# A change to a kernel

A Trainium2 kernel in Tile for eight cores. Each change is traced through the code before it is run; then its result is given, and at the end why.

## The inputs

From the reference program:

~~~python
D_MODEL = 1024
BATCH = 1
SEQ = 1024
DEPTH = 2
N_META = 16
BLOCK_Q = 128
N_A_LAYERS = DEPTH // 2
N_B_LAYERS = DEPTH - N_A_LAYERS
SB_HEADS = 16
SB_HEAD_DIM = D_MODEL // SB_HEADS
DIFF_HEADS = 8
DIFF_QK_DIM = D_MODEL // DIFF_HEADS // 2
DIFF_V_DIM = 2 * DIFF_QK_DIM
ROPE_DIM = DIFF_QK_DIM // 4
ROPE_THETA = 500000.0
D_FF = 4 * D_MODEL
EPS = 1e-6
kernel_name = "yoco_stickbreak_diffattn_hybrid"
_drawn_inputs = setup_float32
def setup_float32(seed: int = 0) -> dict:
    key = jax.random.key(0)
    ks = jax.random.split(key, 20)
    nrm = jax.random.normal
    f32 = jnp.float32
    def w(k, shape, fan_in):
        return nrm(k, shape, f32) * fan_in ** -0.5
    def gain(k, shape):
        return 1.0 + 0.05 * nrm(k, shape, f32)
    return {
        "x": nrm(ks[0], (BATCH, SEQ, D_MODEL), f32),
        "meta_tokens": nrm(ks[1], (N_META, D_MODEL), f32),
        "a_norm_g": gain(ks[2], (N_A_LAYERS, D_MODEL)),
        "a_w_qkv": w(ks[3], (N_A_LAYERS, D_MODEL, 3 * D_MODEL), D_MODEL),
        "a_w_o": w(ks[4], (N_A_LAYERS, D_MODEL, D_MODEL), D_MODEL),
        "kv_norm_g": gain(ks[5], (D_MODEL,)),
        "kv_w": w(ks[6], (D_MODEL, DIFF_HEADS * (2 * DIFF_QK_DIM + DIFF_V_DIM)), D_MODEL),
        "kv_k_norm_g": gain(ks[7], (2, DIFF_QK_DIM)),
        "b_norm_g": gain(ks[8], (N_B_LAYERS, D_MODEL)),
        "b_w_q": w(ks[9], (N_B_LAYERS, D_MODEL, DIFF_HEADS * 2 * DIFF_QK_DIM), D_MODEL),
        "b_q_norm_g": gain(ks[10], (N_B_LAYERS, 2, DIFF_QK_DIM)),
        "b_lambda": 0.1 * nrm(ks[11], (N_B_LAYERS, 4, DIFF_QK_DIM), f32),
        "b_subln_g": gain(ks[12], (N_B_LAYERS, DIFF_V_DIM)),
        "b_w_o": w(ks[13], (N_B_LAYERS, DIFF_HEADS * DIFF_V_DIM, D_MODEL), DIFF_HEADS * DIFF_V_DIM),
        "mlp_norm_g": gain(ks[14], (DEPTH, D_MODEL)),
        "mlp_w_in": w(ks[15], (DEPTH, D_MODEL, D_FF), D_MODEL),
        "mlp_w_out": w(ks[16], (DEPTH, D_FF, D_MODEL), D_FF),
    }
def setup_float32(seed=0):
    import zlib
    import numpy as np
    out = dict(_drawn_inputs(seed))
    spreads = {}
    factors = {'kv_k_norm_g': 5.485, 'b_norm_g': 6.253, 'b_q_norm_g': 4.932, 'b_subln_g': 3.261}
    for name, (base, spread) in spreads.items():
        noise = np.random.default_rng([zlib.crc32(name.encode()), seed]).standard_normal(out[name].shape)
        drawn = base * np.exp(spread * noise) if base else spread * noise
        out[name] = __import__('jax').numpy.asarray(drawn.astype(out[name].dtype))
    for name, factor in factors.items():
        out[name] = (out[name] * factor).astype(out[name].dtype)
    return out
def setup_inputs():
    return {k: jnp.asarray(v).astype(jnp.bfloat16) for k, v in setup_float32(0).items()}
~~~

## The kernel

This version passes the check below. Parts that the changes do not touch are left out, as marked.

~~~python
import math
from contextlib import ExitStack
import numpy as np
import ml_dtypes
import concourse.bass as bass
from concourse import mybir
D = 1024
NM = 16
LAM_INIT = 0.8 - 0.6 * math.exp(-0.3)
EPS = 1e-6
CORES = ("core_a", "core_b", "hbm")
GROUPS = [list(range(8))]
STARTS = [0, 272, 528, 784]
SIZES = [272, 256, 256, 256]
# ... lines 15 to 23 left out
def _consts():
# ... lines 25 to 34 left out
    half = 8
# ... lines 36 to 60 left out
def kernel(tc, ins, outs):
    nc = tc.nc
    F32, F16, BF = mybir.dt.float32, mybir.dt.float16, mybir.dt.bfloat16
    ACT = mybir.ActivationFunctionType
    ALU = mybir.AluOpType
    AX = mybir.AxisListType
    out = outs[0]
    x = ins["x"]
# ... lines 69 to 75 stand in the diff
        ps = st.enter_context(tc.psum_pool(name="ps", bufs=2))
        ET = mybir.EngineType
        st.enter_context(tc.manual_schedule(engines={ET.PE, ET.Activation, ET.DVE, ET.SP}))
        cur = ["x"]
        def T(pe, fn, act=0.0, dve=0.0, par=False, serial=False, sig=None, lat=0.0, deps=()):
            return dict(pe=pe, fn=fn, act=act, dve=dve, par=par, serial=serial, sig=sig, lat=lat, deps=list(deps))
        def bank(shape, dt, nm):
            return ps.tile(shape, dt, name=nm + "_" + cur[0], tag="mm", bufs=3)
        def mm_psum():
            return bank([128, 512], F32, "mm")
        nc.scalar.preload_act_table_set("natural_log_exp_and_others")
        cf = wp.tile([128, f16np.shape[1]], F16, name="cf")
        cb = wp.tile([128, b16np.shape[1]], BF, name="cb")
        NF = 7 * 128
        idf, tri, nones, triM, nM0, nM1, rot = (cf[:, 128 * j : 128 * j + 128] for j in range(7))
        cos, sin = cf[:, NF : NF + 1040], cf[:, NF + 1040 : NF + 2080]
        idb, maskA, maskM, maskB, on1024, on128, blk = (cb[:, 128 * j : 128 * j + 128] for j in range(7))
        scr = nc.dram_tensor("scr", [8, 16], F16)
        n_pace = [0]
        def pace(ap):
            nc.sync.dma_start(out=scr[n_pace[0] : n_pace[0] + 1, :], in_=ap)
            n_pace[0] += 1
        def gvec(ap, n, name):
            t = wp.tile([128, n], BF, name=name + "b")
            with nc.allow_non_contiguous_dma("gain"):
                nc.sync.dma_start(out=t[:], in_=ap)
# ... lines 102 to 114 stand in the diff
            load_w3(wqkv, j, ins["a_w_qkv"][0, :, bass.ds(pid * 128 + 1024 * j, 128)])
        nc.sync.dma_start(out=cb[:], in_=cb_d[:, :])
        wo, win, wout = [], [], []
        for l in range(2):
            wo.append(wp.tile([128, D], BF, name="wo%d" % l))
            win.append(wp.tile([128, 8, 512], BF, name="win%d" % l))
            wout.append(wp.tile([128, 4, D], BF, name="wout%d" % l))
        def load_win(l):
            for q in range(4):
                nc.sync.dma_start(
                    out=win[l][:, 2 * q : 2 * q + 2],
# ... lines 126 to 137 left out
        yTs = {}
# ... lines 139 to 141 left out
        def perm(ap, r=34):
            v = ap.rearrange("p (R r) -> p R r", r=r)
            return v[:, :, 0:2], v[:, :, 2:r]
        def stage0():
# ... lines 146 to 160 left out
            pt = bank([128, 8, 128], F16, "pt")
# ... lines 162 to 165 left out
            ys = [sp.tile([128, 8, RS[c]], F16, name="y%d" % c, tag="y%d" % c, bufs=1) for c in range(4)]
            yt = [sp.tile([128, 8, 8, RS[c]], F16, name="yT%d" % c, tag="yT%d" % c, bufs=1) for c in range(4)]
            gab = ga[:].unsqueeze(2)
            for c in range(4):
                m = 2 if c == 0 else 0
                nc.vector.tensor_tensor(ys[c][:, :, m:], pt[:, :, 32 * c : 32 * c + 32], gab.broadcast_to([128, 8, 32]), ALU.mult)
                if c == 0:
                    nc.vector.tensor_tensor(ys[0][:, :, 0:2], ptm[:], gab.broadcast_to([128, 8, 2]), ALU.mult)
                with tc.collective(replica_groups=GROUPS, shared_outs=[yt[c][:]], sems=1, stream="c%d" % c) as cc:
                    (recv,) = cc.sems
                    inc = cc.remote_dma_broadcast_einops(yt[c][:], ys[c][:], remote_sem=recv, repeat="R p c r -> S p c R r")
                    cc.wait_inc(recv, inc, acquire=[yt[c][:]])
                yTs[c] = yt[c][:].rearrange("p c R r -> p c (R r)")
            pace(ys[3][0:1, 0, 0:16])
        def stage0b():
            cur[0] = "stage0b"
            pt = bank([128, 8, 128], BF, "pth")
            pm = bank([128, 8, 2], BF, "ptmh")
            for d in range(8):
                nc.tensor.transpose(pm[:, d, :], mr[:, 128 * d : 128 * d + 128], idb[:2, :2])
                nc.tensor.transpose(pt[:, d, :], xr[:, 128 * d : 128 * d + 128], idb)
            nc.vector.tensor_copy(hA[:, :, 0:2], pm[:])
            nc.vector.tensor_copy(hA[:, :, 2:130], pt[:])
        qT = wp.tile([128, 1040], F16, name="qT")
        kP = wp.tile([128, 2, 1040], F16, name="kP")
        vP = wp.tile([128, 9, 256], F16, name="vP")
# ... lines 192 to 203 stand in the diff
            if c:
                o = KT[t][0] - STARTS[c]
                return yTs[c][:, d, o : o + 128]
            return yP[0][:, d, KT[t][0] : KT[t][0] + KT[t][1]]
        yP = [None]
        def in_order():
            yP[0] = sp.tile([128, 8, 272], F16, name="yP", tag="yP", bufs=1)
            v = yTs[0].rearrange("p c (R r) -> p c R r", r=34)
            nc.vector.tensor_copy(yP[0][:, :, 0:16].rearrange("p c (R r) -> p c R r", R=8), v[:, :, :, 0:2])
            nc.vector.tensor_copy(yP[0][:, :, 16:272].rearrange("p c (R r) -> p c R r", R=8), v[:, :, :, 2:34])
# ... lines 214 to 224 stand in the diff
                return [(0, 16, m), (16, 256, xx)]
            def dst(ap, src):
                return ap if c else ap.rearrange("p (R r) -> p R r", R=8)
            def fq():
                cur[0] = "qkvA_%d" % c
                for o, w, src in proj(0):
                    nc.vector.tensor_scalar(dst(qT[:, o : o + w], src), src, 0.125, None, ALU.mult)
            def fk():
                cur[0] = "qkvA_%d" % c
                for o, w, src in proj(1):
                    nc.vector.tensor_copy(dst(kP[0:64, 0, o : o + w], src), src[0:64])
                    nc.vector.tensor_copy(dst(kP[64:128, 1, o : o + w], src), src[64:128])
                if c == 0:
                    for hh in range(2):
                        nc.vector.tensor_copy(kM[:, 32 * hh : 32 * hh + 16], kP[:, hh, 0:16])
            def fv(t):
                def f():
                    cur[0] = "qkvA_%d" % c
                    pv = mm_psum()
                    if t == 0:
                        for hh in range(2):
                            nc.vector.tensor_copy(
                                xM[:, :, 32 * hh : 32 * hh + 16].rearrange("p c (R r) -> p c R r", r=2),
                                yTs[0].rearrange("p c (R r) -> p c R r", r=34)[:, :, :, 0:2],
                            )
                        for d in range(8):
                            nc.tensor.matmul(pv[:48, :128], xM[:, d, :], wqkv[:, 2, d], start=d == 0, stop=d == 7)
                        for hh in range(2):
                            nc.vector.tensor_copy(
                                vM[32 * hh : 32 * hh + 16, 64 * hh : 64 * hh + 64],
                                pv[32 * hh : 32 * hh + 16, 64 * hh : 64 * hh + 64],
                            )
                        return
                    for d in range(8):
                        nc.tensor.matmul(pv[:, :128], vcols(c, d, t), wqkv[:, 2, d], start=d == 0, stop=d == 7)
                    nc.vector.tensor_copy(
                        vP[:, t, :].rearrange("p (a b) -> p a b", b=64)[:, 0:4:3, :],
# ... lines 262 to 269 stand in the diff
                L.append(T(0.57, fv(t), dve=0.25))
            return L
        items = []
        for c in range(4):
            for t in range(CT[c][-1], -1, -1):
                items.append((c, t))
# ... lines 276 to 278 left out
        def a1(i):
            c, t = items[i]
            cur[0] = "attnA_%d" % c
            P, n = STARTS[c], SIZES[c]
            kp, kn = KT[t]
            S = ps.tile([128, 512], F32, name="S_" + cur[0], tag="S", bufs=4)
            if t == 0:
                nc.tensor.matmul(S[:, :n], kM[:], qT[:, P : P + n], start=True, stop=True, skip_group_check=True)
                if c == 0:
                    nc.tensor.matmul(S[:, :16], idb, maskM[:, :16], start=False, stop=True, skip_group_check=True)
                v = dict(S=S, lo=0, w=n, S2=S[:, :n], dims=1)
            else:
                lo = max(kp - P, 0)
                w = n - lo
                for hh in range(2):
                    o = hh * w
                    nc.tensor.matmul(S[:, o : o + w], kP[:, hh, kp : kp + 128], qT[:, P + lo : P + n], start=hh == 0, stop=True, skip_group_check=True)
# ... lines 296 to 306 left out
        def a_ln(i):
# ... lines 308 to 310 left out
            s = sp.tile([128, 512], F16, name="spt", tag="spt", bufs=4)
            nc.vector.tensor_tensor(s[:, :m], v["S2"], v["e"][:, :m], ALU.max)
            v["sp"] = s
        def a3(i):
            c, t = items[i]
            cur[0] = "attnA_%d" % c
            v = st_[i]
            S, w, lo, s = v["S"], v["w"], v["lo"], v["sp"]
            n = SIZES[c]
            a, alo = acc_cur.get(c, (None, None))
            if t == 0:
                nc.tensor.matmul(S[:, :n], triM, s[:, :n], start=False, stop=True, skip_group_check=True)
                aw = n - alo
                for hh in range(2):
                    nc.tensor.matmul(S[:, alo:n], (nM0, nM1)[hh], a[:, hh * aw : hh * aw + aw], start=False, stop=True, skip_group_check=True)
            else:
                nc.tensor.matmul(S[:, : 2 * w], tri, s[:, : 2 * w], start=False, stop=True, skip_group_check=True)
                if a is not None:
                    aw = n - alo
                    S3 = S[:, : 2 * w].rearrange("p (h w) -> p h w", h=2)
                    nc.tensor.matmul(
                        S3[:, :, alo - lo : w], nones, a[:, : 2 * aw].rearrange("p (h w) -> p h w", h=2),
                        start=False, stop=True, skip_group_check=True,
                    )
                    na = sp.tile([128, 512], F16, name="na", tag="na", bufs=3)
# ... lines 336 to 342 stand in the diff
                    acc_cur[c] = (na, lo)
                else:
                    acc_cur[c] = (s, lo)
            wT = sp.tile([128, 512], F16, name="wT", tag="wT", bufs=3)
            nc.scalar.activation(wT[:, : v["m"]], v["S2"], ACT.Exp)
            v["wT"] = wT
        def a4(i):
            c, t = items[i]
            cur[0] = "attnA_%d" % c
            v = st_.pop(i)
            n, w, lo = SIZES[c], v["w"], v["lo"]
            first = t == CT[c][-1]
            if first:
                v_o = ps.tile([128, 512], F32, name="o_" + cur[0], tag="acc", bufs=1)
                oTs["ps"] = v_o
            acc_o = oTs["ps"]
            if t == 0:
                nc.tensor.matmul(acc_o[:, :n], vM[:], v["wT"][:, :n], start=False, stop=True, skip_group_check=True)
                oT = sp.tile([128, 272], F16, name="oT", tag="oT", bufs=2)
                if c:
                    nc.vector.tensor_copy(oT[:, :n], acc_o[:, :n])
                else:
                    m, xx = perm(oT[:])
                    nc.vector.tensor_copy(m, acc_o[:, 0:16].rearrange("p (R r) -> p R r", R=8))
                    nc.vector.tensor_copy(xx, acc_o[:, 16:272].rearrange("p (R r) -> p R r", R=8))
# ... lines 368 to 374 left out
        NI = len(items)
        def a_iter(i):
            def fn():
                if 0 <= i + 3 < NI:
                    a1(i + 3)
                if 0 <= i + 2 < NI:
                    a_exp(i + 2)
                if 0 <= i + 1 < NI:
                    a_ln(i + 1)
                if 0 <= i < NI:
                    a3(i)
                if 0 <= i - 1 < NI:
                    a4(i - 1)
            def cols(k):
                if not 0 <= k < NI:
                    return 0
                c, t = items[k]
                return SIZES[c] * (1 if t == 0 else 2) - (2 * max(KT[t][0] - STARTS[c], 0) if t else 0)
            pe = (cols(i + 3) + 2 * cols(i) + cols(i - 1)) / 1950.0
            act = sum(cols(i + k) / 1200.0 + 0.07 for k in (0, 1, 2))
            k = min(max(i + 3, 0), NI - 1)
            sig = None
            if 0 <= i - 1 < NI and items[i - 1][1] == 0:
                sig = "oT0_%d" % items[i - 1][0]
            return T(pe, fn, act=act, dve=act * 0.9, par=True, deps=["qkvA%d" % items[k][0]], sig=sig, lat=0.3)
        evac_i = [0]
        def evac_rs(dst, src):
            evac_i[0] += 1
            if evac_i[0] % 2:
                nc.scalar.copy(dst, src)
            else:
                nc.vector.tensor_copy(dst, src)
# ... lines 407 to 410 left out
        def reduce_scatter(c, rsrc, r):
            rdst = sp.tile([128, 8 * r], F16, name="rdst%d" % c, tag="rdst%d" % c, bufs=1)
            with tc.collective(replica_groups=GROUPS, shared_outs=[rdst[:]], shared_ins=[rsrc[:]], sems=1, stream="c%d" % c) as cc:
                (recv,) = cc.sems
                inc = cc.remote_dma_broadcast_einops(
                    rdst[:], rsrc[:], remote_sem=recv, reduce="R p S f -> S p f", op=ALU.add
                )
                cc.wait_inc(recv, inc, acquire=[rdst[:]], acquire_for_writing=[rsrc[:]])
            return rdst
        def norm_gather(c, l, g, name):
            r = rows(c, l)
            def fn():
                cur[0] = "norm" + name
                rdst = rd.pop(c)
                h = hview(c, l)
                y = sp.tile([128, 8, r], F16, name="y%d" % c, tag="y%d" % c, bufs=1)
                yT = sp.tile([128, 8, 8, r], F16, name="yT%d" % c, tag="yT%d" % c, bufs=1)
                with tc.collective(replica_groups=GROUPS, shared_outs=[yT[:]], sems=1, stream="c%d" % c) as cc:
                    nc.vector.tensor_tensor(h, h, rdst[:].rearrange("p (c r) -> p c r", c=8), ALU.add)
                    sq = sp.tile([128, 8, 34], BF, name="sq", tag="sq")
                    nc.scalar.activation(sq[:, :, :r], h, ACT.Square)
                    if g is not None:
                        hg = sp.tile([128, 8, 34], F32, name="hg", tag="hg")
                        nc.vector.tensor_tensor(hg[:, :, :r], h, g().unsqueeze(2).broadcast_to([128, 8, r]), ALU.mult)
                    pm = mm_psum()
                    for d in range(8):
                        nc.tensor.matmul(pm[:, :r], on1024, sq[:, d, :r], start=d == 0, stop=d == 7)
                    lnv = sp.tile([128, 34], F32, name="lnr", tag="lnr")
                    nc.scalar.activation(lnv[:, :r], pm[:, :r], ACT.Ln, bias=eps_t[:])
                    rstd = sp.tile([128, 34], F32, name="rstd", tag="rstd")
                    nc.scalar.activation(rstd[:, :r], lnv[:, :r], ACT.Exp, scale=-0.5)
                    src = h if g is None else hg[:, :, :r]
                    nc.vector.tensor_tensor(y[:], src, rstd[:, :r].unsqueeze(1).broadcast_to([128, 8, r]), ALU.mult)
                    (recv,) = cc.sems
                    inc = cc.remote_dma_broadcast_einops(yT[:], y[:], remote_sem=recv, repeat="R p c r -> S p c R r")
                    cc.wait_inc(recv, inc, acquire=[yT[:]])
                yTs[c] = yT[:].rearrange("p c R r -> p c (R r)")
            return [T(0.5, fn, sig="y" + name, lat=4.5)]
        def out_tiles(c, l, name, cost, mm, extra=None):
            r = rows(c, l)
# ... lines 451 to 471 stand in the diff
            def mm(p, d):
                nc.tensor.matmul(p, wo[l][:, 128 * d : 128 * d + 128], oTs[c][:, :n], start=True, stop=True)
            return out_tiles(c, l, "proj%d_%d" % (l, c), 0.135, mm)
        def mlp(c, l):
# ... lines 476 to 496 stand in the diff
            return L + out_tiles(c, l, "mlp%d_%d" % (l, c), 0.54, mm)
        kB = wp.tile([128, 1040], F16, name="kB")
        vB = wp.tile([128, 9, 128], F16, name="vB")
        qB = wp.tile([128, 2, 1040], F16, name="qB")
        nc.gpsimd.memset(qB[64:128, 0, :], 0.0)
        nc.gpsimd.memset(qB[0:64, 1, :], 0.0)
        WB = {}
# ... lines 504 to 516 stand in the diff
                    parts = [(qg[:, :n], sq[:, :n], p[:, :n])]
                else:
                    m, xx = perm(p[:, :n])
                    parts = [
                        tuple(a[:, lo:hi].rearrange("p (R r) -> p R r", R=8) for a in (qg, sq)) + (v_,)
                        for lo, hi, v_ in ((0, 16, m), (16, 272, xx))
                    ]
                for dq, ds_, src in parts:
                    nc.vector.tensor_scalar(dq, src, g2[:], None, ALU.mult)
                    nc.scalar.activation(ds_, src, ACT.Square)
                v["qg"], v["sq"] = qg, sq
            def f2():
                cur[0] = "qkvB_%d" % c
                qg, sq = v["qg"], v["sq"]
                pr = mm_psum()
                nc.tensor.matmul(pr[:, :n], rot, qg[:, :n], start=True, stop=True)
                pm = mm_psum()
# ... lines 534 to 540 left out
                nc.vector.tensor_tensor(qg[:, :n], qg[:, :n], cos[:, P : P + n], ALU.mult)
                t2 = sp.tile([128, 272], F16, name="t2", tag="t2")
                nc.vector.tensor_tensor(t2[:, :n], pr[:, :n], sin[:, P : P + n], ALU.mult)
                t3 = sp.tile([128, 272], F32, name="t3", tag="t3", bufs=1)
                nc.vector.tensor_tensor(t3[:, :n], qg[:, :n], t2[:, :n], ALU.add)
                if j == 2:
                    for s in range(2):
                        h = slice(64 * s, 64 * s + 64)
# ... lines 549 to 559 stand in the diff
                    kp, kn = KT[t]
                    pv = mm_psum()
                    for d in range(8):
                        nc.tensor.matmul(pv[:kn, :128], vcols(c, d, t), WB["w"][:, 1, d], start=d == 0, stop=d == 7)
# ... lines 564 to 570 stand in the diff
            P, n = STARTS[c], SIZES[c]
            V = {0: {}, 1: {}}
            box = {}
            def b1(u):
                def fn():
                    cur[0] = "attnB_%d" % c
                    v = V[u]
                    t = 2 * c + u
                    qp = 16 + 128 * t
                    nk = 16 + 128 * (t + 1)
                    pieces = []
                    hi = nk
                    while hi > 0:
                        lo = max(0, hi - 512)
                        pieces.append((lo, hi))
                        hi = lo
                    Ssb = sp.tile([128, 2, 1040], F32, name="Ssb", tag="Ssb", bufs=2)
                    mx = sp.tile([128, 2, 4], F32, name="mx", tag="mx")
                    for ip, (lo, hi) in enumerate(pieces):
                        w = hi - lo
                        for s in range(2):
                            S = ps.tile([128, 512], F32, name="S_" + cur[0], tag="S", bufs=4)
                            nc.tensor.matmul(S[:, :w], qB[:, s, qp : qp + 128], kB[:, lo:hi], start=True, stop=True, skip_group_check=True)
                            if ip == 0:
                                nc.tensor.matmul(S[:, w - 128 : w], idb, maskB, start=False, stop=True, skip_group_check=True)
                            nc.vector.tensor_scalar(
                                Ssb[:, s, lo:hi], S[:, :w], 1.0, -3e38, ALU.mult, ALU.max, accum_out=mx[:, s, ip : ip + 1]
                            )
                    nm = sp.tile([128, 2], F32, name="nm", tag="nm")
                    nc.vector.tensor_reduce(nm[:], mx[:, :, : len(pieces)], axis=AX.X, op=ALU.max, negate=True)
                    pt = sp.tile([128, 2, 1040], F16, name="pt16", tag="pt16")
                    ds = sp.tile([128, 2], F32, name="ds", tag="ds")
                    for s in range(2):
                        nc.scalar.activation(pt[:, s, :nk], Ssb[:, s, :nk], ACT.Exp, bias=nm[:, s : s + 1], accum_out=ds[:, s : s + 1])
                    v.update(pt=pt, ds=ds, nk=nk, t=t)
                nk = 16 + 128 * (2 * c + u + 1)
                return T(2 * nk / 1950.0 + 0.1, fn, act=2 * nk / 1200.0 + 0.4, dve=2 * nk / 960.0 + 0.4)
            def b3(u):
                def fn():
                    cur[0] = "attnB_%d" % c
                    v = V[u]
                    pt, ds, nk = v["pt"], v["ds"], v["nk"]
                    rc = sp.tile([128, 2], F32, name="rc", tag="rc")
                    nc.vector.reciprocal(rc[:], ds[:])
                    nc.vector.tensor_tensor(rc[:, 1:2], rc[:, 1:2], nlam[:], ALU.mult)
                    for s in range(2):
                        nc.vector.tensor_scalar(pt[:, s, :nk], pt[:, s, :nk], rc[:, s : s + 1], None, ALU.mult)
                    wq = sp.tile([128, 1040], F16, name="wq", tag="wq")
                    nc.vector.tensor_tensor(wq[:, :nk], pt[:, 0, :nk], pt[:, 1, :nk], ALU.add)
                    v["wq"] = wq
                return T(0, fn, dve=(16 + 128 * (2 * c + u + 1)) / 960.0 + 0.4)
            def b4(u):
                def fn():
                    cur[0] = "attnB_%d" % c
                    v = V[u]
                    t, wq = v["t"], v["wq"]
                    wT = sp.tile([128, 9, 128], F16, name="wTB", tag="wTB")
                    ptr = bank([128, 8, 128], F16, "ptr")
                    for j in range(t + 1):
                        nc.tensor.transpose(ptr[:, j, :], wq[:, 16 + 128 * j : 144 + 128 * j], idf)
                    nc.scalar.copy(wT[:, 1 : t + 2, :], ptr[:, : t + 1, :])
                    ptm = bank([128, 8, 128], F16, "ptm")
                    nc.tensor.transpose(ptm[:16, 0, :], wq[:, 0:16], idf)
                    nc.vector.tensor_copy(wT[:16, 0, :], ptm[:16, 0, :])
                    v["wT"] = wT
                return T(0.07 * (2 * c + u + 2), fn, act=0.11 * (2 * c + u + 2), dve=0.1, serial=True, sig="aB%d" % c if u else None)
            def b5(u):
                def fn():
                    cur[0] = "attnB_%d" % c
                    v = V[u]
                    t, wT = v["t"], v["wT"]
                    if u == 0:
                        box["acc"] = ps.tile([128, 512], F32, name="o_" + cur[0], tag="acc", bufs=1)
                    acc_o = box["acc"]
                    order = list(range(1, t + 2)) + [0]
                    for j in order:
                        kn = KT[j][1]
                        nc.tensor.matmul(
                            acc_o[:, 128 * u : 128 * u + 128], vB[:kn, j, :], wT[:kn, j, :],
                            start=j == 1, stop=j == 0, skip_group_check=True,
                        )
                return T(0.07 * (2 * c + u + 2), fn)
            def b6():
                cur[0] = "attnB_%d" % c
                acc_o = box["acc"]
                sq = sp.tile([128, 256], BF, name="sqo", tag="sqo")
                nc.scalar.activation(sq[:], acc_o[:, :256], ACT.Square)
                pm = mm_psum()
# ... lines 659 to 661 left out
                nc.scalar.activation(lnv[:], lnv[:], ACT.Exp, scale=-0.5)
                oT = sp.tile([128, 272], F16, name="oT", tag="oT", bufs=2)
                nc.vector.scalar_tensor_tensor(oT[:, :256], acc_o[:, :256], gsl[:], lnv[:], ALU.mult, ALU.mult)
                oTs[c] = oT
            return [b1(0), b1(1), b3(0), b4(0), b3(1), b5(0), b4(1), b5(1), T(0.2, b6, act=0.9, dve=0.4, sig="oT1_%d" % c, lat=0.3)]
        def finish(c):
# ... lines 668 to 686 stand in the diff
        def loads0():
            nc.sync.dma_start(out=wo[0][:], in_=ins["a_w_o"][0])
            gm[0] = gvec(ins["mlp_norm_g"][0].rearrange("(c p) -> p c", p=128), 8, "gm0")
            pace(kP[0:1, 0, 0:16])
            load_win(0)
            load_wout(0)
            nc.sync.dma_start(out=cf[:, NF:], in_=cf_d[:, NF:])
            gl["kv"] = gvec(ins["kv_norm_g"].rearrange("(c p) -> p c", p=128), 8, "gkv")
            gl["b"] = gvec(ins["b_norm_g"][0].rearrange("(c p) -> p c", p=128), 8, "gb")
            gl["k2"] = gvec(ins["kv_k_norm_g"].rearrange("s (d o) -> (s d) o", o=1), 1, "gk2")
            gl["q2"] = gvec(ins["b_q_norm_g"][0].rearrange("s (d o) -> (s d) o", o=1), 1, "gq2")
            gl["sub"] = gvec(ins["b_subln_g"][0].rearrange("(d o) -> d o", o=1), 1, "gsub")
            gm[1] = gvec(ins["mlp_norm_g"][1].rearrange("(c p) -> p c", p=128), 8, "gm1")
            gl["lam"] = wp.tile([128, 4, 64], BF, name="lamt")
            nc.sync.dma_start(out=gl["lam"][:], in_=ins["b_lambda"][0:1].broadcast_to([128, 4, 64]))
        def loads1():
            pace(oTs[1][0:1, 0:16])
            w = WB["w"] = wp.tile([128, 3, 8, 128], F16, name="wkv")
            load_w3(w.bitcast(BF) if 0 else w[:].bitcast(BF), 0, ins["kv_w"][:, bass.ds(pid * 128, 128)])
            load_w3(w[:].bitcast(BF), 1, ins["kv_w"][:, bass.ds(pid * 128 + 1024, 128)])
            load_w3(w[:].bitcast(BF), 2, ins["b_w_q"][0])
            nc.sync.dma_start(out=wo[1][:], in_=ins["b_w_o"][0])
# ... lines 709 to 716 stand in the diff
            load_wout(1)
        def lam():
            lpr = wp.tile([128, 2, 64], F32, name="lpr")
            l4 = gl["lam"][:].rearrange("p (a b) d -> p a b d", b=2)
            nc.vector.tensor_tensor(lpr[:], l4[:, :, 0, :], l4[:, :, 1, :], ALU.mult)
            lsm = wp.tile([128, 2], F32, name="lsm")
            nc.vector.tensor_reduce(lsm[:], lpr[:], axis=AX.X, op=ALU.add)
# ... lines 724 to 726 left out
            nc.vector.tensor_scalar(nlam[:], nlam[:], -LAM_INIT, None, ALU.add)
            nc.vector.tensor_scalar(gsl[:], gl["sub"][:], 1.0 - LAM_INIT, None, ALU.mult)
        streams = []
        def add(prio, L, deps=(), sig=None, lat=0.3):
            if sig is not None:
                L[-1]["sig"], L[-1]["lat"] = sig, lat
# ... lines 733 to 758 stand in the diff
        while left:
            best = None
            for s_ in left:
                th = s_["L"][s_["i"]]
                need = th["deps"] + (s_["deps"] if s_["i"] == 0 else [])
# ... lines 764 to 771 left out
            th["fn"]()
# ... lines 773 to 781 left out
            nxt = s_["L"][s_["i"]] if s_["i"] < len(s_["L"]) else None
            s_["ready"] = done + 0.2 if th["par"] or (nxt and nxt["serial"]) else max(e, done - 1.5)
# ... lines 784 to 787 left out
~~~

## The check

Each version is built for the chip and then run in the instruction-level simulator with its race detector on. The run must end, and the outputs must be finite and agree with the reference within bounds. A version can fail by a data race, a semaphore race, a deadlock, NaN or inf, wrong values, a read of memory that it has not written, or a refusal by the build. The simulator fills memory that was never written with NaN and refuses most reads of bytes that still belong to an earlier tile. Tile gives a tile its slot at its first write; tiles of one tag take their slots in the order in which the code first writes them, while other ready work may be reordered; a deadlock over slots is found when the kernel is built.

## Change 1, to the kernel above

~~~diff
--- before.py
+++ after.py
@@ -69,7 +69,6 @@
     f16np, b16np = _consts()
     cf_d = nc.inline_tensor(f16np, name="cf16")
     cb_d = nc.inline_tensor(b16np, name="cb16")
-    fin_d = [nc.dram_tensor("finbuf%d" % c, [256, D], BF) for c in range(4)]
     with ExitStack() as st:
         wp = st.enter_context(tc.sbuf_pool(name="wp", bufs=1))
         sp = st.enter_context(tc.sbuf_pool(name="sp", bufs=2))
@@ -102,13 +101,13 @@
             return t
         def load_w3(dst, j, ap):
             nc.sync.dma_start(out=dst[:, j], in_=ap.rearrange("(c p) f -> p c f", p=128))
+        nc.scalar.dma_start(out=cf[:, 0:NF], in_=cf_d[:, 0:NF])
         xr = wp.tile([128, D], BF, name="xr")
         mr = wp.tile([2, D], BF, name="mr")
         pid = nc.sync.partition_id()
-        for c in range(4):
-            nc.sync.dma_start(out=xr[32 * c : 32 * c + 32, :], in_=x[0, bass.ds(pid * 32 + 256 * c, 32), :])
+        xv = x[0].rearrange("(c q) f -> c q f", c=4)[:, bass.ds(pid * 32, 32), :]
+        nc.sync.dma_start(out=xr[:].rearrange("(c q) f -> c q f", c=4), in_=xv)
         nc.sync.dma_start(out=mr[:], in_=ins["meta_tokens"][bass.ds(pid * 2, 2), :])
-        nc.sync.dma_start(out=cf[:, 0:NF], in_=cf_d[:, 0:NF])
         wqkv = wp.tile([128, 3, 8, 128], BF, name="wqkv", tag="wqkv")
         ga = gvec(ins["a_norm_g"][0].rearrange("(c p) -> p c", p=128), 8, "ga")
         for j in range(3):
@@ -192,12 +191,12 @@
         kM = wp.tile([128, 128], F16, name="kM")
         vM = wp.tile([128, 128], F16, name="vM")
         xM = wp.tile([128, 8, 48], F16, name="xM")
-        nc.gpsimd.memset(kP[64:128, 0, :], 0.0)
-        nc.gpsimd.memset(kP[0:64, 1, :], 0.0)
-        nc.gpsimd.memset(vP[:], 0.0)
-        nc.gpsimd.memset(kM[:], 0.0)
-        nc.gpsimd.memset(vM[:], 0.0)
-        nc.gpsimd.memset(xM[:], 0.0)
+        nc.vector.memset(kP[64:128, 0, :], 0.0)
+        nc.vector.memset(kP[0:64, 1, :], 0.0)
+        nc.vector.memset(vP[:], 0.0)
+        nc.vector.memset(kM[:], 0.0)
+        nc.vector.memset(vM[:], 0.0)
+        nc.vector.memset(xM[:], 0.0)
         KT = [(0, 16)] + [(16 + 128 * i, 128) for i in range(8)]
         CT = [[0, 1, 2], [3, 4], [5, 6], [7, 8]]
         def vcols(c, d, t):
@@ -214,11 +213,19 @@
         def qkvA(c):
             P, n = STARTS[c], SIZES[c]
             L = []
+            PS = {}
+            def half(j):
+                def f():
+                    cur[0] = "qkvA_%d" % c
+                    PS[j] = mm_psum()
+                    for d in range(4):
+                        nc.tensor.matmul(PS[j][:, :n], wqkv[:, j, d], yTs[c][:, d, :], start=d == 0, stop=False)
+                return T(0.57, f)
             def proj(j):
                 xT = yTs[c]
-                p = mm_psum()
-                for d in range(8):
-                    nc.tensor.matmul(p[:, :n], wqkv[:, j, d], xT[:, d, :], start=d == 0, stop=d == 7)
+                p = PS.pop(j)
+                for d in range(4, 8):
+                    nc.tensor.matmul(p[:, :n], wqkv[:, j, d], xT[:, d, :], start=False, stop=d == 7)
                 if c:
                     return [(P, n, p[:, :n])]
                 m, xx = perm(p[:, :n])
@@ -262,8 +269,7 @@
                         pv[:, :128].rearrange("p (a b) -> p a b", b=64),
                     )
                 return f
-            L.append(T(1.15, fq, dve=0.5))
-            L.append(T(1.15, fk, dve=0.8))
+            L += [half(0), T(0.57, fq, dve=0.5), half(1), T(0.57, fk, dve=0.8)]
             if c == 0:
                 L.append(T(0, in_order, dve=0.7))
             for t in CT[c][::-1]:
@@ -336,7 +342,7 @@
                     na3 = na[:, : 2 * w].rearrange("p (h w) -> p h w", h=2)
                     s3 = s[:, : 2 * w].rearrange("p (h w) -> p h w", h=2)
                     if alo > lo:
-                        nc.gpsimd.tensor_copy(na3[:, :, : alo - lo], s3[:, :, : alo - lo])
+                        nc.vector.tensor_copy(na3[:, :, : alo - lo], s3[:, :, : alo - lo])
                     nc.vector.tensor_tensor(
                         na3[:, :, alo - lo :], a[:, : 2 * aw].rearrange("p (h w) -> p h w", h=2), s3[:, :, alo - lo :], ALU.add
                     )
@@ -451,21 +457,39 @@
             n = 8 * r
             per = 2 if n <= 256 else 1
             L = []
+            P2 = {}
             def f(g):
+                def pre():
+                    cur[0] = name
+                    P2[g] = mm_psum()
+                    mm(P2[g][:, :n], g * per)
                 def fn():
                     cur[0] = name
                     if g == 0:
                         rsrcs[c] = sp.tile([128, 8, 8 * r], F16, name="rsrc%d" % c, tag="rsrc%d" % c, bufs=1)
-                    p = mm_psum()
-                    for b in range(per):
-                        mm(p[:, b * n : b * n + n], g * per + b)
+                    if cost < 0.3 or per == 1:
+                        p = mm_psum()
+                        for b in range(per):
+                            mm(p[:, b * n : b * n + n], g * per + b)
+                    else:
+                        p = P2.pop(g)
+                        mm(p[:, n : 2 * n], g * per + 1)
                     dst = rsrcs[c][:].rearrange("p S (c r) -> p c S r", c=8)[:, g * per : g * per + per]
-                    evac_rs(dst, p[:, : per * n].rearrange("p (c S r) -> p c S r", c=per, S=8))
+                    src = p[:, : per * n].rearrange("p (c S r) -> p c S r", c=per, S=8)
+                    if cost < 0.3:
+                        evac_rs(dst, src)
+                    else:
+                        nc.scalar.copy(dst, src)
                     if g == 8 // per - 1:
                         rd[c] = reduce_scatter(c, rsrcs[c], r)
-                return fn
+                return pre, fn
             for g in range(8 // per):
-                L.append(T(cost * per, f(g), act=0.25 * per, dve=0.3 * per, sig="rs_" + name if g == 8 // per - 1 else None, lat=5.0))
+                pre, fn = f(g)
+                k = per
+                if cost >= 0.3 and per == 2:
+                    L.append(T(cost, pre))
+                    k = 1
+                L.append(T(cost * k, fn, act=0.25 * per, dve=0.3 * per * (cost < 0.3), sig="rs_" + name if g == 8 // per - 1 else None, lat=5.0))
             return L
         def proj_o(c, l):
             n = 8 * rows(c, l)
@@ -476,21 +500,28 @@
             n = 8 * rows(c, l)
             L = []
             hids = {}
-            def fin(m):
+            PS = {}
+            def fin0(m):
+                def fn():
+                    cur[0] = "mlp%d_%d" % (l, c)
+                    PS[m] = mm_psum()
+                    for d in range(4):
+                        nc.tensor.matmul(PS[m][:, :n], win[l][:, d, 128 * m : 128 * m + 128], yTs[c][:, d, :], start=d == 0, stop=False)
+                return fn
+            def fin1(m):
                 def fn():
                     cur[0] = "mlp%d_%d" % (l, c)
                     if m == 0:
                         hids[0] = sp.tile([128, 4, 272], F16, name="hid", tag="hid")
-                    hid = hids[0]
-                    p = mm_psum()
-                    for d in range(8):
-                        nc.tensor.matmul(p[:, :n], win[l][:, d, 128 * m : 128 * m + 128], yTs[c][:, d, :], start=d == 0, stop=d == 7)
+                    p = PS.pop(m)
+                    for d in range(4, 8):
+                        nc.tensor.matmul(p[:, :n], win[l][:, d, 128 * m : 128 * m + 128], yTs[c][:, d, :], start=False, stop=d == 7)
                     rl = sp.tile([128, 272], F16, name="rl", tag="rl", bufs=3)
                     nc.scalar.activation(rl[:, :n], p[:, :n], ACT.Relu)
-                    nc.vector.tensor_tensor(hid[:, m, :n], rl[:, :n], rl[:, :n], ALU.mult)
+                    nc.vector.tensor_tensor(hids[0][:, m, :n], rl[:, :n], rl[:, :n], ALU.mult)
                 return fn
             for m in range(4):
-                L.append(T(1.1, fin(m), act=0.3, dve=0.2))
+                L += [T(0.55, fin0(m)), T(0.55, fin1(m), act=0.3, dve=0.2)]
             def mm(p, d):
                 for m in range(4):
                     nc.tensor.matmul(p, wout[l][:, m, 128 * d : 128 * d + 128], hids[0][:, m, :n], start=m == 0, stop=m == 3)
@@ -504,13 +535,19 @@
         def normrope(c, j):
             P, n = (16, 256) if c == 0 and j == 2 else (STARTS[c], SIZES[c])
             v = {}
+            def f0():
+                cur[0] = "qkvB_%d" % c
+                v["p"] = mm_psum()
+                for d in range(4):
+                    rhs = yTs[c][:, d, :] if c or j == 0 else perm(yTs[c][:, d, :])[1]
+                    nc.tensor.matmul(v["p"][:, :n], WB["w"][:, j, d], rhs, start=d == 0, stop=False)
             def f1():
                 cur[0] = "qkvB_%d" % c
                 g2 = gl["q2" if j == 2 else "k2"]
-                p = mm_psum()
-                for d in range(8):
+                p = v["p"]
+                for d in range(4, 8):
                     rhs = yTs[c][:, d, :] if c or j == 0 else perm(yTs[c][:, d, :])[1]
-                    nc.tensor.matmul(p[:, :n], WB["w"][:, j, d], rhs, start=d == 0, stop=d == 7)
+                    nc.tensor.matmul(p[:, :n], WB["w"][:, j, d], rhs, start=False, stop=d == 7)
                 qg = sp.tile([128, 272], F16, name="qg", tag="qg")
                 sq = sp.tile([128, 272], BF, name="sq2", tag="sq2")
                 if c or j:
@@ -549,11 +586,11 @@
                         nc.vector.tensor_tensor(qB[h, s, P : P + n], t3[h, :n], lnv[h, :n], ALU.mult)
                 else:
                     nc.vector.tensor_tensor(kB[:, P : P + n], t3[:, :n], lnv[:, :n], ALU.mult)
-            return T(1.1, f1, act=0.35, dve=0.35), T(0.3, f2, act=0.7, dve=1.0, serial=True)
+            return T(0.55, f0), T(0.55, f1, act=0.35, dve=0.35), T(0.3, f2, act=0.7, dve=1.0, serial=True)
         def qkvB(c):
             P = STARTS[c]
-            k1, k2 = normrope(c, 0)
-            q1, q2 = normrope(c, 2)
+            k0, k1, k2 = normrope(c, 0)
+            q0, q1, q2 = normrope(c, 2)
             def fv(t):
                 def fn():
                     cur[0] = "qkvB_%d" % c
@@ -564,7 +601,7 @@
                     nc.vector.tensor_copy(vB[:kn, t, :], pv[:kn, :128])
                 return T(0.57, fn, dve=0.2)
             vs = [fv(t) for t in CT[c]]
-            return [k1, q1, k2] + ([T(0, in_order, dve=0.7)] if c == 0 else []) + vs[:1] + [q2] + vs[1:]
+            return [k0, k1, q0, q1, k2] + ([T(0, in_order, dve=0.7)] if c == 0 else []) + vs[:1] + [q2] + vs[1:]
         nlam = wp.tile([128, 1], F32, name="nlam")
         gsl = wp.tile([128, 1], F32, name="gsl")
         def attnB(c):
@@ -668,19 +705,22 @@
             def fn():
                 cur[0] = "finish_%d" % c
                 rdst = rd.pop(c)
-                hb = sp.tile([128, 8, 32], BF, name="hb", tag="hb")
-                fd = fin_d[c]
-                with tc.collective(replica_groups=GROUPS, shared_outs=[fd[:, :]], sems=1, stream="c%d" % c) as cc:
+                hb = sp.tile([128, 8, 32], BF, name="hb", tag="hb", bufs=1)
+                fd = sp.tile([128, 8, 256], BF, name="fd", tag="fd", bufs=1)
+                with tc.collective(replica_groups=GROUPS, shared_outs=[fd[:]], sems=1, stream="c%d" % c) as cc:
                     nc.vector.tensor_tensor(hb[:], hview(c, 1), rdst[:].rearrange("p (c r) -> p c r", c=8), ALU.add)
-                    pt = bank([128, 8, 128], BF, "ptf")
-                    for d in range(8):
-                        nc.tensor.transpose(pt[:32, d, :], hb[:, d, :], idb)
-                    fin = sp.tile([32, D], BF, name="fin", tag="fin")
-                    nc.vector.tensor_copy(fin[:], pt[:32].rearrange("p c f -> p (c f)"))
+                    pt = bank([128, 2, 128], BF, "ptf")
+                    for b in range(2):
+                        for a in range(4):
+                            nc.tensor.transpose(pt[32 * a : 32 * a + 32, b, :], hb[:, 2 * a + b, :], idb)
+                    fin = sp.tile([128, 256], BF, name="fin", tag="fin", bufs=1)
+                    nc.vector.tensor_copy(fin[:], pt[:].rearrange("p c f -> p (c f)"))
                     (recv,) = cc.sems
-                    inc = cc.remote_dma_broadcast_einops(fd[:, :], fin[:], remote_sem=recv, repeat="R r f -> S (R r) f")
-                    cc.wait_inc(recv, inc, acquire=[fd[:, :]])
-                nc.sync.dma_start(out=out[0, 256 * c : 256 * c + 256, :], in_=fd[:, :])
+                    inc = cc.remote_dma_broadcast_einops(fd[:], fin[:], remote_sem=recv, repeat="R p f -> S p R f")
+                    cc.wait_inc(recv, inc, acquire=[fd[:]])
+                for a in range(4):
+                    dst = out[0, 256 * c : 256 * c + 256, 256 * a : 256 * a + 256].rearrange("(R r) f -> r R f", R=8)
+                    nc.sync.dma_start(out=dst, in_=fd[32 * a : 32 * a + 32])
             return [T(0.7, fn)]
         gm = [None, None]
         gl = {}
@@ -709,8 +749,8 @@
         def fold(j):
             def fn():
                 w, g = WB["w"], gl["b" if j == 2 else "kv"]
-                nc.gpsimd.tensor_tensor(w[:, j], w[:, j].bitcast(BF), g[:].unsqueeze(2).broadcast_to([128, 8, 128]), ALU.mult)
-            return T(0, fn, sig="wkv" if j == 2 else None)
+                nc.vector.tensor_tensor(w[:, j], w[:, j].bitcast(BF), g[:].unsqueeze(2).broadcast_to([128, 8, 128]), ALU.mult)
+            return T(0, fn, dve=0.7, sig="wkv" if j == 2 else None)
         def loads2():
             pace(oTs[2][0:1, 0:16])
             load_win(1)
@@ -733,26 +773,26 @@
             streams.append(dict(prio=prio, L=L, i=0, ready=0.0, deps=list(deps)))
         stage0()
         for c in range(4):
-            add(10 + c, qkvA(c), ["x%d" % c], sig="qkvA%d" % c)
-        add(20, [a_iter(i) for i in range(-3, NI + 1)])
+            add(10 + c if c else 7, qkvA(c), ["x%d" % c], sig="qkvA%d" % c)
+        add(8, [a_iter(i) for i in range(-3, NI + 1)])
         add(5, [T(0.7, stage0b, dve=1.3, sig="h")], ["qkvA0"])
         add(0, [T(0, loads0, sig="l0")], ["qkvA0"])
         add(0, [T(0, loads1, sig="l1")], ["oT0_1"])
         add(0, [T(0, loads2, sig="l2")], ["oT0_2"])
-        add(1, [fold(0), fold(1), fold(2)], ["l1"], lat=8)
+        add(1, [fold(0), fold(1), fold(2)], ["yb0"])
         add(1, [T(0, lam, sig="lam")], ["oT0_3", "l0"])
         for c in range(4):
             k = "%d" % c
-            add(30 + c, proj_o(c, 0), ["oT0_" + k, "l0"])
-            add(29 + c / 10, norm_gather(c, 0, lambda: gm[0][:], "a" + k), ["rs_proj0_" + k, "h"])
+            add(9, proj_o(c, 0), ["oT0_" + k, "l0"])
+            add(9, norm_gather(c, 0, lambda: gm[0][:], "a" + k), ["rs_proj0_" + k, "h"])
             add(50 + c, mlp(c, 0), ["ya" + k] + ["!rs_mlp0_%d" % (c - 1)] * (c > 0))
             add(28 + c / 10, norm_gather(c, 0, None, "b" + k), ["rs_mlp0_" + k])
             add(60 + c, qkvB(c), ["yb" + k, "wkv"] + ["!qkvB%d" % (c - 1)] * (c > 0), sig="qkvB" + k)
-            add(70 + c, attnB(c), ["qkvB%d" % j for j in range(c + 1)] + ["lam"] + ["!aB%d" % (c - 1)] * (c > 0))
+            add(25, attnB(c), ["qkvB%d" % j for j in range(c + 1)] + ["lam"] + ["!aB%d" % (c - 1)] * (c > 0))
             add(27 + c / 10, proj_o(c, 1), ["oT1_" + k])
             add(26 + c / 10, norm_gather(c, 1, lambda: gm[1][:], "c" + k), ["rs_proj1_" + k])
             add(80 + c, mlp(c, 1), ["yc" + k, "l2"] + ["!rs_mlp1_%d" % (c - 1)] * (c > 0))
-            add(90 + c, finish(c), ["rs_mlp1_" + k])
+            add(28, finish(c), ["rs_mlp1_" + k])
         sigs = {"x%d" % c: 1.6 * c for c in range(4)}
         t = A = V = 0.0
         left = [s_ for s_ in streams if s_["L"]]
~~~

### Trace

1. Hunks, in the diff's order.
- `fin_d`, the four DRAM buffers, is removed.
- The `cf[:, 0:NF]` load moves to the scalar queue. The four `xr` loads become one DMA through `xr[:].rearrange("(c q) f -> c q f", c=4)`.
- Memsets of `kP`, `vP`, `kM`, `vM`, `xM` move from gpsimd to vector.
- `qkvA`: the q and k projections each split into `half(j)` (d 0..3) and `proj(j)` (d 4..7), with a tag `mm` tile (bufs=3) held between tasks.
- The `na3` copy moves to vector.
- `out_tiles`: for `cost >= 0.3` and `per == 2` the pair splits into `pre` and `fn`; evacuation goes to scalar.
- `mlp`: `fin0` and `fin1`, tag `mm` held between them.
- `normrope`: `f0` and `f1`, same split; `qkvB` list extended.
- `finish`: new `pt` [128,2,128], `fin` [128,256], `fd` [128,8,256] in SBUF, four output DMAs.
- `fold` moves to vector, now depends on `yb0` instead of `l1`.
- Priorities of the streams change.

2. The `xr` load. `xr` is `[128, D]` in SBUF, row 1024 elements. The destination view has shape [4, 32, 1024]. Index (c, q, f) names partition 32c+q. Dim 0 steps 32 partitions, count 4. Dim 1 steps one partition, count 32. Dim 2 steps one element, count 1024. The source `xv` is [4, 32, 1024] with steps 256·1024, 1024, 1, so row 256c + 32·pid + q, the same rows as the old loop. On the source, c and q cannot merge: 256 rows against 32.

3. Does that destination reach the intended partitions? The Trainium skill, "DMA: Bandwidth & Descriptors", states that an SBUF-side pattern whose non-leading dim steps whole partitions is mis-addressed: the partition comes from dim 0 only, and later steps apply inside that partition's row. It adds that the compiler refuses only the plain transposed form. By hand under that reading: c=0, q=0 lands in partition 0, bytes 0..2047, correct. c=0, q=1 lands in partition 0 at bytes 2048..4095, past the end of the `xr` row. c=3, q=31 lands in partition 96 at offset 31·2048 = 63488. Only partitions 0, 32, 64, 96 of `xr` would be written, and 62 KiB of neighbouring bytes overwritten in each. The operand breaks the hardware rule as printed. Whether the builder refuses it is not shown in the printed lines.

4. Who reads `xr`? `stage0b` has `nc.tensor.transpose(pt[:, d, :], xr[:, 128 * d : 128 * d + 128], idb)` over all 128 partitions. The first lines of `stage0` are left out. If the kernel were built, this read would meet 124 unwritten partitions, after an out-of-row write. Either way the load is illegal on every schedule, and it is the second DMA issued.

5. `cf` on the scalar queue: a plain copy with equal dtype, legal on a hardware-generated queue. Its readers are tracked per tile; the later `cf[:, NF:]` load covers disjoint columns. Its scalar neighbour is the table preload, which shares no memory with it.

6. The vector memsets of `kP` start at partitions 64 and 0 with 64 partitions, SBUF, F16. `fk` writes `kP[0:64, 0]` and `kP[64:128, 1]`, the complementary halves. `vP`, `kM`, `vM`, `xM` are overwritten in part later, a write after write on one tile that Tile orders. The `na3` copy is SBUF to SBUF, both from partition 0.

7. Split accumulation, c=0, n=272. `half(0)`: d=0 has `start=True`, d=1..3 add, `stop=False`. `proj(0)`: d=4..7 add, stop at 7. The bits hold as long as no other `start=True` hits that bank; `PS[j]` is live, and two live tiles share no bank. `mlp` and `normrope` follow the same counts, 4+4 = 8. In `out_tiles`, `pre` fills `[:, :n]` with m=0..3 complete, then `fn` starts `[:, n:2n]`. That start clears bits and keeps data, and the first half takes no further adds. For mlp layer 0, c=0, n=272 gives `per=1`, and the unsplit branch runs.

8. Can the held `mm` tiles exhaust three slots? A held tile is released by a later task of its own stream. If streams A, B, C each run a first half and stream D then allocates, D's matmul stands on the PE queue ahead of the second halves under `manual_schedule`, and a cycle results. `mlp(c)` is chained by `!rs_mlp`, `qkvB` by `!qkvB`; `qkvA(1..3)` are not chained. A task such as `f2` takes two tiles itself. The selection lines of the scheduler (764 to 781) are left out, so this stays possible and unproven.

9. `finish` layout. Transpose (a, b) puts feature block d=2a+b, token r, at `pt[32a + r, b, :]`. `fin[32a+r, 128b+f]` holds feature 256a+128b+f. After the broadcast, `fd[32a+r, R, :]` goes to `out` row 256c+32R+r, columns 256a..256a+255: for a=3, R=7, r=31, row 256c+255, columns 768..1023. The mapping is right. Output partitions 0, 32, 64, 96 are tile positions that the Trainium skill, "TensorE: Matmul & The Clock Gate", allows. All eight transposes read 128 rows and write aligned even runs. The DMA source `fd[32a : 32a+32]` takes partitions from dim 0 only.

10. `fd` has one tag with `bufs=1` for four chunks on streams c0..c3, written by remote cores. Chunk c+1's broadcast must follow every core's four output DMAs of chunk c. The tile is declared in `shared_outs`; the entry handshake of `tc.collective` is not printed. A race here is possible, and comes at the very end. SBUF grows by 4 KiB for `fd` and shrinks for `fin` from 4 KiB to 512 bytes.

11. `fold` reads `WB["w"]`, `gl["kv"]`, `gl["b"]` at trace time. `yb0` follows `rs_mlp0_0`; `l1` follows `oT0_1` at priority 0. With attention raised to priority 8, `oT0_1` most likely precedes a full projection, two reductions and an MLP for chunk 0; otherwise a missing key stops the build. The in-place multiply reads BF and writes F16 at the same addresses, element for element, two bytes each, and `tensor_tensor` has no two-port mode.

12. Weighing. The certain fault is the `xr` destination whose second dim steps partitions (steps 2 to 4), met at the start on every schedule. It is an operand that the hardware rules do not allow and is fixed at build time, so a refusal by the build is the forecast; an unwritten or out-of-bounds access is the runner-up should it be built. The `mm` slot cycle and the `fd` reuse are only possible and rank below.

Verdict before the run: the build refuses it (chance of passing: 12 in 100).

### Result

The version read memory that it had not written, or went out of bounds.

~~~text
concourse.bass_interp.WorkerFailure: Worker process crashed during simulation: 1 (exit code 1), 2 (exit code 1), 3 (exit code 1), 4 (exit code 1), 5 (exit code 1), 7 (exit code 1)
Worker 1 raised ValueError: xr_109: access pattern [[32768, 4], [1, 32768]] at element offset 0, with 2-byte elements, spans bytes [0, 65536) of each partition, counted from the tensor's first byte there, but the tensor's bytes there are [0, 2048). On trn2 a run past the end does not wrap into the next partition: it lands on whatever is allocated after the tensor in the same one. Keep the access inside the tensor, or allocate one tensor that covers the whole range
(The other workers' errors are in this exception's `raised`, and on stderr.)
~~~

## Trying a fix

Step 3 found this fault. In worker 1's message, `xr_109` has [32768, 4], which steps 32 rows of 1024 elements, and [1, 32768], which runs 65536 bytes along one partition's 2048-byte row. The repair to try is one DMA per block, with 32 partitions in dim 0.

~~~diff
--- before.py
+++ after.py
@@ -106,6 +106,6 @@
         mr = wp.tile([2, D], BF, name="mr")
         pid = nc.sync.partition_id()
-        xv = x[0].rearrange("(c q) f -> c q f", c=4)[:, bass.ds(pid * 32, 32), :]
-        nc.sync.dma_start(out=xr[:].rearrange("(c q) f -> c q f", c=4), in_=xv)
+        for c in range(4):
+            nc.sync.dma_start(out=xr[32 * c : 32 * c + 32, :], in_=x[0, bass.ds(pid * 32 + 256 * c, 32), :])
         nc.sync.dma_start(out=mr[:], in_=ins["meta_tokens"][bass.ds(pid * 2, 2), :])
         wqkv = wp.tile([128, 3, 8, 128], BF, name="wqkv", tag="wqkv")
~~~

Each destination `xr[32 * c : 32 * c + 32, :]` now steps one row per partition, stays inside 2048 bytes, and the four cover all 128 partitions. The run reached simulation, so the build found no slot deadlock on the `mm` tiles and no missing key in `fold`. What the early crash may have hidden is a race on the single `fd` slot shared by four chunks, or wrong values from the split accumulations. A pass is more likely than not. Chance of passing: 77 in 100.

The patched version passed the check.

The run confirms that four loads of 32 partitions each, with rows of 2048 bytes, cure the fault; the patched version was not run on a chip. The patch gives up the single `xr` load and nothing else of the change. The other hunks passed together, and no run tested one of them alone. The rule also leaves room for doing the blocking on the DRAM side, which no run tried.

## Why change 1 failed

The Trainium skill, "DMA: Bandwidth & Descriptors", decides the case: an SBUF-side DMA takes its partition from dim 0 alone, and a pattern whose later dim steps whole partitions builds and mis-addresses. Before the change, each load had the partitions in dim 0 and one row behind it.

A chip would be harmed too (not run): by that rule only partitions 0, 32, 64 and 96 of `xr` receive data, and the 63488 bytes after the row are overwritten in each.

The trace in hindsight. Steps 2 to 4 found the faulty operand, and their numbers hold. Step 12 chose the wrong stage: "fixed at build time, so a refusal by the build is the forecast". It assumed that an illegal static pattern is refused. Step 3 had already cited the page on which the compiler refuses only the plain transposed form, and had admitted that a refusal "is not shown in the printed lines". With no printed refusal, a write at offset 63488 of a 2048-byte row pointed to an out-of-bounds access at run time.

The patched version passed, and the patch touches neither the held `mm` tiles (step 8) nor the shared `fd` slot (step 10); neither failed in the simulator.

To carry over. When several DMAs into or out of partition ranges of an SBUF tile are merged by splitting the partition axis with `rearrange`, compute the bytes that the dims after dim 0 span and compare them with the tile's row. The page says that, apart from the plain transposed form, which the compiler refuses, and a destination walked through a DGE shape register, which is exempt, such a pattern builds; here, where the message shows the later dims as one run, [1, 32768], it did build. For such a run past the tile's row, the failure to expect is an out-of-bounds access in the simulator and misplaced data on a chip.
